# A change to a kernel

A Trainium2 kernel in raw Bass. Each change is traced through the code before it is run; then its result is given, and at the end why.

## The inputs

From the reference program:

~~~python
D_MODEL = 1024
BATCH = 1
SEQ = 1024
DEPTH = 2
GROUP_W = D_MODEL // 4
SSM_HEADS = 4
SSM_HEAD_DIM = GROUP_W // SSM_HEADS
SSM_GROUPS = 2
SSM_STATE = 128
SSM_CONV = 4
SSM_CHUNK = 128
SSM_XBC = GROUP_W + 2 * SSM_GROUPS * SSM_STATE
MLA_HEADS = 4
MLA_NOPE = 64
MLA_ROPE = 32
MLA_V = GROUP_W // MLA_HEADS
MLA_Q_RANK = 256
MLA_KV_RANK = 128
RET_HEADS = 4
RET_DK = 64
RET_DV = GROUP_W // RET_HEADS
RET_CHUNK = 128
NSA_HEADS = 4
NSA_DK = 64
NSA_DV = GROUP_W // NSA_HEADS
NSA_CMP_LEN = 32
NSA_CMP_STRIDE = 16
NSA_CMP_HID = 256
NSA_SLC_LEN = 64
NSA_TOPN = 16
NSA_WIN = 512
D_FF = 4 * D_MODEL
Q_BLOCK = 128
ROPE_THETA = 10000.0
EPS = 1e-5
NEG_INF = -1e30
FORCED_SCORE = 1e9
DEEPNORM_ALPHA = (2.0 * DEPTH) ** 0.25
DEEPNORM_BETA = (8.0 * DEPTH) ** -0.25
D_IN = sum(IN_SPLITS)
kernel_name = 'hybrid_ssd_mla_retention_nsa'
~~~

The reference program's inputs, by name, type and shape:

~~~text
x: float32 [1, 1024, 1024]
ln_emb_g: float32 [1024]
ln_emb_b: float32 [1024]
w_in: float32 [2, 1024, 3120]
conv_w: float32 [2, 4, 768]
conv_b: float32 [2, 768]
dt_bias: float32 [2, 4]
a_log: float32 [2, 4]
d_skip: float32 [2, 4]
ssm_norm_g: float32 [2, 256]
q_norm_g: float32 [2, 256]
w_uq: float32 [2, 256, 384]
kv_norm_g: float32 [2, 128]
w_ukv: float32 [2, 128, 512]
cmp_pe_k: float32 [2, 32, 64]
cmp_w1_k: float32 [2, 2048, 256]
cmp_w2_k: float32 [2, 256, 64]
cmp_pe_v: float32 [2, 32, 64]
cmp_w1_v: float32 [2, 2048, 256]
cmp_w2_v: float32 [2, 256, 64]
w_out: float32 [2, 1024, 1024]
ln1_g: float32 [2, 1024]
ln1_b: float32 [2, 1024]
w_mlp1: float32 [2, 1024, 4096]
w_mlp2: float32 [2, 4096, 1024]
ln2_g: float32 [2, 1024]
ln2_b: float32 [2, 1024]
~~~

## The kernel

This version passes the check below. Parts that the changes do not touch are left out, as marked.

~~~python
from collections import namedtuple
from contextlib import ExitStack, contextmanager
import numpy as np
import concourse.bass as bass
from concourse import mybir
F32 = mybir.dt.float32
F32R = mybir.dt.float32r
ACT = mybir.ActivationFunctionType
ALU = mybir.AluOpType
AX = mybir.AxisListType
P = 128
D = 1024
T = 1024
DEPTH = 2
NT = T // P
KT = D // P
GW = D // 4
# ... lines 18 to 24 left out
DFF = 4 * D
# ... lines 26 to 41 left out
Sum = namedtuple("Sum", "width need keys first score_T mask_T values dest gate add")
# ... lines 43 to 87 left out
def phase(nc, *names):
    first = min(nc.free_semaphores)
    sems = [nc.alloc_semaphore(n, num=first + i) for i, n in enumerate(names)]
# ... lines 91 to 107 left out
def level(nc, c, name):
    gap = (HALVES_AT - nc.sbuf_base) % 1024
    if gap:
        c.enter_context(nc.sbuf_tensor(f"{name}_room", [P, gap // 4], F32))
class Norm(namedtuple("Norm", "stats mv var rstd shift power gain bias")):
    pass
def norm_tiles(nc, c, tag):
    sb = lambda n, shape: c.enter_context(nc.sbuf_tensor(f"{tag}_{n}", shape, F32))
    return Norm(sb("stats", [P, NT, 2, 6]), sb("mv", [P, NT, 2]), sb("var", [P, NT]), sb("rstd", [P, NT]),
                sb("shift", [P, NT]), sb("power", [P, 1]), sb("gain", [P, D]), sb("bias", [P, D]))
def embed(nc, x, gain, bias, h, dtr, residual, hi, lo, ahead, ident, next_w):
    with ExitStack() as c:
        n = norm_tiles(nc, c, "emb")
        tr = c.enter_context(nc.psum_tensor("emb_tr", [P, 6, 512], F32))
        zp = c.enter_context(nc.psum_tensor("emb_zp", [P, 2, 512], F32))
        raw = first_columns_of(ahead.tile)
        whi, wlo = (c.enter_context(nc.sbuf_tensor(f"emb_{n}", [P, KT, FIRST], F32R)) for n in ("whi", "wlo"))
        s = c.enter_context(phase(nc, *(f"x_loaded{t}" for t in range(NT)), "gains_loaded", "power_set", "stats_ready", "moments_ready",
# ... lines 126 to 287 left out
FF = 2 * P
G = DFF // FF
Product = namedtuple("Product", "left right uses")
PLUS, MINUS = ALU.add, ALU.subtract
PRODUCTS = {
# ... lines 293 to 300 left out
def dense(nc, l, w, h, dtr, residual, blocks, hi, lo, ahead, ident, out_rows, next_w):
# ... lines 302 to 304 left out
    HT = NT // 2
    with ExitStack() as c:
        n1 = norm_tiles(nc, c, f"norm{l}")
        tr = c.enter_context(nc.psum_tensor(f"dense{l}_tr", [P, 4, 512], F32))
        acc = c.enter_context(nc.psum_tensor(f"dense{l}_acc", [P, 4, 512], F32))
        s = c.enter_context(phase(nc, "gains_loaded", "wo_loaded0", "wo_loaded1", "wo_loaded2", "wo_loaded3", "wo_hi", "wo_lo", "y_turned", "y_hi", "y_lo", "out_ready",
                                  "h_added", "power_set", "stats_ready", "moments_ready", "var_ready", "rstd_ready",
                                  "shift_ready", "centred", "scaled", "normed", "z_stored0", "z_stored1", "z_stored2", "h_loaded0", "h_loaded1",
                                  "z_turned", "tile_hi", "tile_lo", "sum_ready", "split_hi", "split_lo", "w1_loaded0", "w1_loaded1",
                                  "multiplied", "copied2", "copied5", "copied1", "relu12", "relu21", "ready12", "ready21",
                                  "e_ready", "read12", "read21", "f_ready", "read22", "read11", "ready22", "ready11", "blocks_ready",
                                  "blocks_stored0", "blocks_stored1", "a_loaded0", "a_loaded1", "a_loaded2", "w2_loaded0", "w2_loaded1", "w2_loaded2",
                                  "w2_summed", "chunk_hi", "chunk_lo", "chunk_done", "z_loaded", "down_added",
                                  "h_turned", "h_hi", "h_lo", "in_hi", "in_lo", "z_ready", "z_taken",
                                  *(f"h_stored{t}" for t in range(NT))))
        h_stored = [s.h_stored0, s.h_stored1, s.h_stored2, s.h_stored3, s.h_stored4, s.h_stored5, s.h_stored6, s.h_stored7]
        h_loaded, z_stored = [s.h_loaded0, s.h_loaded1], [s.z_stored0, s.z_stored1, s.z_stored2]
# ... lines 322 to 332 stand in the diff
        over = lambda n, shape, kb, dt=F32: nc.alloc_sbuf_tensor_at(f"mlp{l}_{n}", shape, dt, offset=wo_at + 1024 * kb)
        ring_high = over("ring_high", [P, 2, 2, 4, P], 0, F32R)
        sums = {i: over(f"sums{i}", [P, 2, 4, 512], kb, F32R) for i, kb in ((1, 8), (6, 24), (7, 40))}
        copy2, f = over("copy2", [P, 2, 512], 56), over("f", [P, 2, 512], 60)
        copy5, copy1 = (t[:].rearrange("p (b n) -> p b n", b=2) for t in (n1.gain, n1.bias))
        flat = h[:].rearrange("p t d -> p (t d)")
        stage = [flat[:, 7 * 512 * b:7 * 512 * (b + 1)].rearrange("p (i n) -> p i n", i=7) for b in range(2)]
        a12, a21 = flat[:, 14 * 512:15 * 512], flat[:, 15 * 512:16 * 512]
        z_tile = lambda t: h[:, t % 3, :]
        raw_z = lambda t: (h[:, 4 + t, :] if t < HT else h[:, 3, :] if t == HT else z_tile(t)).rearrange("p (b k n) -> p b k n", b=2, k=4)
        raw1 = [ahead.tile[:, 0:KT * FF].rearrange("p (k f) -> p k f", k=KT), raw_own[:].rearrange("p (k f) -> p k f", k=KT)]
        w1_v = w1.rearrange("(k p) f -> p k f", p=P)
        w1_block = lambda g, block: raw1[g % 2][:, 4 * block[1]:4 * block[1] + 4, P * block[0]:P * block[0] + P]
        order = [(g, i) for i in (2, 4, 5, 3, 1, 6, 7) for g in range(2)] + [(g, i) for g in range(2, G) for i in (2, 5, 4, 3, 1, 6, 7)]
        N = len(order)
        at = {gi: p for p, gi in enumerate(order)}
        ring = lambda p: ring_low[:, p % RING] if p % RING < 4 else ring_high[:, p % RING - 4]
        T_OF = {2: (0, 0), 4: (1, 0), 5: (1, 1), 3: (0, 1)}
        splits = [(kind, t) for t in range(5) for kind in ("tile", "left") if t < 4 or kind == "tile"]
        splits += [("tile", 5), ("tile", 6), ("left", 4), ("left", 5), ("tile", 7)]
        for first, i in ((6, 1), (8, 6), (10, 7)):
            splits += [("left", first), ("left", first + 1)] + [(i, t) for t in range(HT)]
        splits += [("left", p) for p in range(12, N)]
# ... lines 356 to 362 stand in the diff
                rows, tokens_ = T_OF[i]
                cut = lambda x: x[:, 4 * rows:4 * rows + 4, 512 * tokens_:512 * (tokens_ + 1)]
                return cut(hi), cut(lo)
            return sums[i][:, 0], sums[i][:, 1]
        def source(item):
            if item in sum_at:
                return temp_of(item)
            g, i = order[item[1]]
            return w1_block(g, PRODUCTS[i].left[0][0])
        def halves(item):
            kind, n = item
            if kind == "left":
                return ring(n)[:, 0], ring(n)[:, 1]
            if kind == "tile":
                cut = lambda x: x[:, 4:8, here(n)] if n < HT else x[:, 0:4, here(n)]
                return cut(hi), cut(lo)
            return sums[kind][:, 0, :, here(n)], sums[kind][:, 1, :, here(n)]
        def split_high(act, item):
            if item in sum_at:
                act.wait_ge(s.sum_ready, sum_at[item] + 1)
            if item[0] == "left":
                g, i = order[item[1]]
                act.wait_ge(w1_loaded[g % 2], 16 * (g // 2) + 16)
                if item[1] >= RING:
                    act.wait_ge(s.multiplied, item[1] - RING + 1)
            act.activation(halves(item)[0], source(item), ACT.Copy).then_inc(s.split_hi, 1)
        def split_low(dve, item):
            high, low = halves(item)
            dve.wait_ge(s.split_hi, split_at[item] + 1)
# ... lines 392 to 399 stand in the diff
                g, i = order[p]
                (a, b), op = PRODUCTS[i].left
                dve.wait_ge(w1_loaded[g % 2], 16 * (g // 2) + 16)
                dve.tensor_tensor(temp_of(("left", p)), w1_block(g, a), w1_block(g, b), op).then_inc(s.sum_ready, 1)
        def turn_banks(t):
            return (acc[:, 2, :], acc[:, 3, :]) if t == 6 else (tr[:, 2, :], tr[:, 3, :])
        by_rows = lambda bank: bank.rearrange("p (k n) -> p k n", k=4)
        def tile_highs(act, t):
            banks = [by_rows(b) for b in turn_banks(t)]
            own = 0 if t < HT else 1
# ... lines 410 to 412 left out
            if t > HT:
# ... lines 414 to 416 left out
        def tile_lows(dve, t):
            banks = [by_rows(b) for b in turn_banks(t)]
            own = 0 if t < HT else 1
            part = slice(4 * own, 4 * own + 4)
            dve.wait_ge(s.tile_hi, 2 * t + 1)
            dve.tensor_tensor(lo[:, part, here(t)], banks[own], hi[:, part, here(t)].bitcast(F32), MINUS).then_inc(s.tile_lo, 1)
            dve.wait_ge(s.tile_hi, 2 * t + 2)
            temp_free(dve, ("tile", t))
            dve.tensor_tensor(temp_of(("tile", t)), banks[1 - own], raw_z(t)[:, own], MINUS).then_inc(s.sum_ready, 1)
        def turn_z(pe, t):
# ... lines 427 to 431 left out
            elif t:
                before = 5 if t == 7 else t - 1
                pe.wait_ge(s.tile_lo, before + 1)
                pe.wait_ge(s.sum_ready, sum_at["tile", before] + 1)
            for half, bank in enumerate(turn_banks(t)):
# ... lines 437 to 513 left out
        def out_tensor(pe):
# ... lines 515 to 532 left out
            for k in range(KT):
                pe.wait_ge(s.wo_lo, k + 1)
                for t in range(2):
                    for half in range(2):
                        mm = products(t, half, k)
                        if k == KT - 1:
                            mm.then_inc(s.out_ready, 1)
                if 1 <= k < NT - 1:
                    turn_y(k + 1)
            for t in range(2, NT):
                pe.wait_ge(s.y_lo, 2 * t + 2)
                for half in range(2):
# ... lines 545 to 547 left out
                    mm.then_inc(s.out_ready, 1)
                turn_z(pe, t - 2)
        def out_scalar(act):
# ... lines 551 to 569 left out
            for t in range(2, NT - 1):
                tile_highs(act, t - 2)
                centre(act, t)
                split_high(act, ("tile", t - 2))
                if t < 6:
                    split_high(act, ("left", t - 2))
            tile_highs(act, 5)
            split_high(act, ("tile", 5))
# ... lines 578 to 586 stand in the diff
                    part = slice(4 * half, 4 * half + 4)
                    dve.wait_ge(s.y_hi, 2 * t + half + 1)
                    dve.tensor_tensor(lo[:, part, here(t)], tr[:, 2 * (t % 2) + half, :].rearrange("p (k n) -> p k n", k=4),
                                      hi[:, part, here(t)].bitcast(F32), ALU.subtract).then_inc(s.y_lo, 1)
            def add(t):
                for half in range(2):
# ... lines 593 to 595 left out
                    dve.wait_ge(s.out_ready, m + 1)
# ... lines 597 to 618 left out
            for t in range(2, NT - 1):
                add(t)
                shift(dve, t)
                tile_lows(dve, t - 2)
                gain(dve, t)
                bias(dve, t)
                split_low(dve, ("tile", t - 2))
                if t < 6:
                    left_sum(dve, t - 2)
                    split_low(dve, ("left", t - 2))
            add(NT - 1)
            tile_lows(dve, 5)
            shift(dve, NT - 1)
            split_low(dve, ("tile", 5))
            tile_lows(dve, 6)
# ... lines 634 to 642 stand in the diff
        in_ring = lambda n, shape, kb, dt=F32: nc.alloc_sbuf_tensor_at(f"mlp{l}_{n}", shape, dt, offset=ring_at + 1024 * kb)
# ... lines 644 to 652 stand in the diff
        sums_to = lambda n: sum(len(terms(i)) == 2 for i in range(n + 1))
        w2_v = w2.rearrange("(g f p) d -> f p g d", f=2, p=P)
        block_rows = lambda i: blocks[i - 1].rearrange("(k p) t -> p k t", p=P)
        banks = [[tr[:, b, :], acc[:, b, :], acc[:, 2 + b, :], tr[:, 2 + b, :]] for b in range(2)]
        uses = [PRODUCTS[i].uses for i in DOWN]
        added_to = lambda j, q: HT * sum(len(u) for u in uses[:j]) + (q + 1) * len(uses[j])
# ... lines 659 to 661 left out
        in_hi, in_lo = (nc.alloc_sbuf_tensor_at(f"mlp{l}_in{n}", [P, KT, FIRST], F32R, offset=wo_at + 1024 * 24 + 4 * KT * FIRST * i)
                        for i, n in enumerate(("hi", "lo")))
# ... lines 664 to 667 left out
        ADD_AT = {(j, q): CH * (j + 1) + (2 * q if j == 4 else q) for j in range(len(DOWN) - 1) for q in range(HT)}
        NORM_AT = {CH * 5 + 2 * q + 1: q for q in range(HT)}
        TURN_AT = {CH * 6 + 2 + q: q for q in range(HT)}
        HALF_AT = {CH * 6 + 3 + q: q for q in range(HT)}
# ... lines 672 to 680 left out
        with nc.Block() as block:
            @block.sync
            def _(sp):
                def store_blocks(g):
                    sp.wait_ge(s.blocks_ready, g + 1)
                    sp.dma_start(blocks[:, g * P:(g + 1) * P, :].rearrange("i p t -> p i t"), stage[g % 2]).then_inc(blocks_stored[g % 2], 16)
                def load_chunk(n):
# ... lines 688 to 690 left out
                    else:
                        sp.wait_ge(s.split_lo, len(splits))
                    if n == 1:
                        sp.wait_ge(s.f_ready, G)
                    if n == 2:
                        sp.wait_ge(s.multiplied, N)
# ... lines 697 to 699 left out
                    sp.dma_start(a_raw(n), block_rows(DOWN[j])[:, 2 * ch:2 * ch + 2, :]).then_inc(a_loaded[n % 3], 16)
                    for b, (rows, cols) in enumerate(terms(n)):
# ... lines 702 to 705 left out
                for g in range(G - 1):
                    if g + 2 < G:
                        sp.wait_ge(s.split_lo, split_at["left", at[g, 7]] + 1)
# ... lines 709 to 712 left out
                store_blocks(G - 1)
                for n in range(2, CHUNKS):
                    load_chunk(n)
                    if n == 5:
                        sp.wait_ge(s.blocks_stored0, 8 * G)
                        sp.wait_ge(s.blocks_stored1, 8 * G)
# ... lines 719 to 724 left out
                for t in range(NT):
                    sp.wait_ge(s.normed, NT + t + 1)
                    sp.dma_start(store_to[here(t), :], h[:, t, :]).then_inc(h_stored[t], 16)
                    if not last and t == HT:
# ... lines 729 to 738 left out
            def _(pe):
                def multiply(p):
                    g, i = order[p]
                    pe.wait_ge(s.split_lo, split_at["left", p] + 1)
                    if g < 2:
                        if i in (2, 5):
                            pe.wait_ge(s.tile_lo, HT if i == 2 else NT)
                        else:
                            pe.wait_ge(s.split_lo, split_at[("tile", HT - 1) if i == 4 else ("tile", NT - 1) if i == 3 else (i, HT - 1)] + 1)
                        if i in (1, 5):
                            pe.wait_ge(s.h_added, 2 * NT)
                        if i in (1, 6):
                            pe.wait_ge(s.sum_ready, sum_at["tile", NT - 1] + 1)
                            pe.wait_ge(s.tile_lo, NT)
                    elif i in (2, 5, 1, 6):
                        pe.wait_ge({2: s.read12, 5: s.read21, 1: s.read11, 6: s.read22}[i], g - 1)
# ... lines 755 to 758 left out
                    left, (xh, xl) = ring(p), right(i)
                    begin = i in (2, 5, 1, 6)
                    for k in range(4):
                        pe.matmul(bank, left[:, 0, k, :], xh[:, k, :], start=(begin and k == 0), stop=False, skip_group_check=True)
                        pe.matmul(bank, left[:, 0, k, :], xl[:, k, :], start=False, stop=False, skip_group_check=True)
                        mm = pe.matmul(bank, left[:, 1, k, :], xh[:, k, :], start=False, stop=(k == 3), skip_group_check=True)
                    mm.then_inc(s.multiplied, 1)
                def chunk_tile(n, q):
# ... lines 767 to 769 left out
                    if ch == 0:
                        if j >= 2:
                            pe.wait_ge(s.down_added, added_to(j - 2, q))
                        else:
                            for read in (s.read12, s.read21, s.read11, s.read22):
                                pe.wait_ge(read, G - 1 + j)
# ... lines 776 to 795 left out
                def project(t):
# ... lines 797 to 800 left out
                    else:
                        pe.wait_ge(s.down_added, added_to(len(DOWN) - 2, HT - 1))
# ... lines 803 to 809 left out
                for p in range(3, N):
                    multiply(p)
                for n in range(CHUNKS - 2):
                    pe.wait_ge(s.chunk_lo, 2 * n + 2)
                    for q in range(HT):
# ... lines 815 to 817 left out
                for q in range(HT):
# ... lines 819 to 822 left out
                if not last:
                    for t in range(HT):
                        project(t)
                        turn_h(NT + HT + t)
                    for t in range(HT, NT):
                        project(t)
            @block.scalar
            def _(act):
                def copy(p):
                    g, i = order[p]
                    act.wait_ge(s.multiplied, p + 1)
                    if i == 2:
                        if g >= 2:
                            act.wait_ge(s.read11, g - 1)
                        act.activation(copy2[:, g % 2, :], tr[:, g % 2, :], ACT.Copy).then_inc(s.copied2, 1)
                    elif i == 5:
# ... lines 839 to 843 left out
                    elif i == 1:
                        if g >= 2:
                            act.wait_ge(s.f_ready, g - 1)
                        act.activation(copy1[:, g % 2, :], acc[:, 2 + g % 2, :], ACT.Copy).then_inc(s.copied1, 1)
                def activate(g, i):
                    dst, bank, relu, ready = (a12, tr[:, g % 2, :], s.relu12, s.ready12) if i == 4 else (a21, acc[:, g % 2, :], s.relu21, s.ready21)
                    act.wait_ge(s.multiplied, at[g, i] + 1)
                    if g:
                        act.wait_ge(s.blocks_ready, g)
                    else:
                        act.wait_ge(s.sum_ready, sum_at[7, HT - 1] + 1)
                        for stored, n in zip(z_stored, (48, 48, 32)):
                            act.wait_ge(stored, n)
# ... lines 857 to 862 stand in the diff
                    else:
                        act.wait_ge(s.multiplied, N - 2 + n // 2)
                    act.wait_ge(a_loaded[n % 3], 16 * (n // 3) + 16)
                    act.activation(a_halves[n % 3][:, 0], a_raw(n), ACT.Copy).then_inc(s.chunk_hi, 1)
                    act.wait_ge(w2_loaded[n % 3], loads_to(n))
                    if len(terms(n)) == 2:
                        act.wait_ge(s.w2_summed, sums_to(n))
                    act.activation(w2_halves[n % 3][:, 0], w2_raw(n)[:, 0], ACT.Copy).then_inc(s.chunk_hi, 1)
                def take(t):
                    act.wait_ge(s.z_ready, t + 1)
                    act.wait_ge(h_stored[t], 16)
                    act.activation(h[:, t, GW:2 * GW], z_bank(t)[:, 0:GW], ACT.Copy)
                    act.activation(dtr[:, t, :], z_bank(t)[:, GW:FIRST], ACT.Copy).then_inc(s.z_taken, 1)
                def highs(m):
                    high_half(act, m, 0)
                    high_half(act, m, 1)
# ... lines 879 to 885 stand in the diff
                    split_high(act, ("left", first + 1))
                    for t in range(HT):
                        split_high(act, (i, t))
                        if n == 0 and t in (1, 3):
                            copy(at[t // 2, 5])
                        if n == 1 and t in (1, 3):
# ... lines 892 to 907 stand in the diff
                        chunk_highs(n + 2)
                    if n in NORM_AT:
                        centre(act, NT + NORM_AT[n])
                    if not last:
                        if n in HALF_AT:
# ... lines 913 to 919 left out
                for t in range(HT, NT):
                    centre(act, NT + t)
                    if not last:
                        if t > HT:
                            highs(NT + t - 1)
                        take(t - HT)
                if not last:
                    highs(2 * NT - 1)
                    for t in range(HT, NT):
                        take(t)
            @block.vector
            def _(dve):
# ... lines 932 to 938 left out
                    dve.tensor_tensor(copy2[:, g % 2, :], tr[:, g % 2, :], copy5[:, g % 2, :], MINUS).then_inc(s.read12, 1)
                def rest21(g):
                    dve.wait_ge(s.relu21, g + 1)
                    dve.tensor_tensor(f[:, g % 2, :], acc[:, g % 2, :], copy5[:, g % 2, :], MINUS).then_inc(s.read21, 1)
                def rest1(g):
# ... lines 944 to 951 stand in the diff
                    dve.wait_ge(s.f_ready, g + 1)
                    if g >= 2:
                        dve.wait_ge(blocks_stored[g % 2], 16 * (g // 2))
                    else:
                        for stored, n in zip(z_stored, (48, 48, 32)):
# ... lines 957 to 975 stand in the diff
                        (a, b), op = PRODUCTS[i].left
                        mm = dve.tensor_tensor(stage[g % 2][:, i - 1, :], part[a], part[b], op)
                    mm.then_inc(s.blocks_ready, 1)
                def collect(p):
                    g, i = order[p]
                    if g >= 2:
                        if i == 4:
                            gather(g)
                            rest12(g)
                        elif i == 3:
# ... lines 986 to 992 stand in the diff
                        rest1(g)
                        if g:
                            quarter22(g)
                    if i == 6 and g != 1:
# ... lines 997 to 1014 stand in the diff
                        dve.wait_ge(w2_loaded[n % 3], loads_to(n))
                        dve.tensor_tensor(w2_raw(n)[:, 0], w2_raw(n)[:, 0], w2_raw(n)[:, 1], op).then_inc(s.w2_summed, 1)
                def chunk_lows(n):
                    a, b = a_halves[n % 3], w2_halves[n % 3]
                    dve.wait_ge(s.chunk_hi, 2 * n + 1)
                    dve.tensor_tensor(a[:, 1], a_raw(n), a[:, 0].bitcast(F32), MINUS).then_inc(s.chunk_lo, 1)
                    dve.wait_ge(s.chunk_hi, 2 * n + 2)
                    dve.tensor_tensor(b[:, 1], w2_raw(n)[:, 0], b[:, 0].bitcast(F32), MINUS).then_inc(s.chunk_lo, 1)
                def add(j, q):
                    dve.wait_ge(s.chunk_done, tile_done(j, q))
                    dve.wait_ge(s.z_loaded, 16 * NT)
                    if j:
                        dve.wait_ge(s.down_added, added_to(j - 1, HT - 1))
                    for (tokens_, cols), op in uses[j]:
                        part = h[:, HT * tokens_ + q, 512 * cols:512 * (cols + 1)]
                        if any(quarter == (tokens_, cols) for u in uses[:j] for quarter, _ in u):
                            i = dve.tensor_tensor(part, part, banks[j % 2][q], op)
                        else:
                            i = dve.scalar_tensor_tensor(part, part, ALPHA, banks[j % 2][q], ALU.mult, op)
                        i.then_inc(s.down_added, 1)
                def lows(m):
# ... lines 1036 to 1057 stand in the diff
                        chunk_lows(n + 2)
                    for (j, q), where in ADD_AT.items():
                        if where == n:
                            add(j, q)
                            if j == 4:
                                dve.wait_ge(s.down_added, added_to(j, q))
# ... lines 1064 to 1078 left out
                for t in range(HT, NT):
                    add(len(DOWN) - 1, t - HT)
                    dve.wait_ge(s.down_added, added_to(len(DOWN) - 1, t - HT))
# ... lines 1082 to 1084 left out
                    if t > HT:
                        gain(dve, NT + t - 1)
                    shift(dve, NT + t)
                    if t > HT:
                        bias(dve, NT + t - 1)
                        if not last and t > HT + 1:
# ... lines 1091 to 1106 left out
def mixers(nc, l, proj, proj_T, tok, tab, w, ahead, ident, hi, lo, y, dtr):
# ... lines 1108 to 1116 left out
    slot_at = {place: UT + i for i, place in enumerate(places)}
# ... lines 1118 to 1124 left out
    with ExitStack() as c:
        sb = lambda n, shape, dt=F32: c.enter_context(nc.sbuf_tensor(f"{tag}_{n}", shape, dt))
# ... lines 1127 to 1133 left out
        y_ssd, z, y_ret, stage = (y[:, :, GW * i:GW * (i + 1)] for i in range(4))
# ... lines 1135 to 1157 left out
        acc = [c.enter_context(nc.psum_tensor(f"{tag}_acc{i}", [P, 512], F32)) for i in range(3)]
        newp, trp, rowsp, cbp, yp = (c.enter_context(nc.psum_tensor(f"{tag}_{n}", [P, 512], F32))
                                     for n in ("newp", "trp", "rowsp", "cbp", "yp"))
        s = c.enter_context(phase(nc, "loaded0", "loaded1", "first_hi", "first_lo", "whi_ready", "wlo_ready", "unit_done", "taken", "stored0", "stored1",
# ... lines 1162 to 1178 left out
        def chunk_at(unit, first, step, n=NT):
            t, j = divmod(unit - first, step)
            return (t, j) if 0 <= t < n else (None, None)
        with nc.Block() as block:
            @block.sync
            def _(sp):
# ... lines 1185 to 1188 left out
                def store(g, half):
                    sp.wait_ge(s.taken, unit_of(slot_at[g, 4 * half + 3]) + 1)
                    here = stage[:, 4 * half:4 * half + 4, :]
# ... lines 1192 to 1260 left out
            def _(pe):
# ... lines 1262 to 1311 left out
                def state_space(t, j):
# ... lines 1313 to 1326 left out
                    elif j == 1:
# ... lines 1328 to 1333 left out
                    elif j == 2:
# ... lines 1335 to 1355 left out
                def retention(t, j):
# ... lines 1357 to 1367 left out
                    elif j == 1:
# ... lines 1369 to 1388 left out
                    elif j == 2:
# ... lines 1390 to 1396 left out
                    elif j == 3:
# ... lines 1398 to 1423 left out
            def _(act):
# ... lines 1425 to 1444 left out
                def take(slot):
# ... lines 1446 to 1452 left out
                    if by_features(g):
                        act.activation(stage[:, t - 1:t + 1, :], acc[unit % 3][:].rearrange("p (a c) -> p a c", c=GW), ACT.Copy).then_inc(s.taken, 1)
                    else:
                        act.activation(stage[:, t, 0:n], acc[unit % 3][:, 0:n], ACT.Copy).then_inc(s.taken, 1)
                def state_space(t, j):
# ... lines 1458 to 1463 left out
                    elif j == 1:
                        act.wait_ge(s.e_masked, t + 1)
                        act.activation(E[:], E[:], ACT.Exp).then_inc(s.e_ready, 1)
                    elif j == 2:
# ... lines 1468 to 1470 left out
                def square(t):
                    act.wait_ge(s.y_gated, t + 1)
                    act.activation(junk[:], y_ssd[:, t, :], ACT.Square, accum_out=ss[:, t:t + 1]).then_inc(s.squared, 1)
                def retention(t, j):
# ... lines 1475 to 1480 left out
                    elif j == 2:
# ... lines 1482 to 1487 left out
                def ret_square(t):
# ... lines 1489 to 1491 left out
                    act.activation(off[:], heads(y_ret[:, t, :]), ACT.Square).then_inc(s.ret_squared, 1)
# ... lines 1493 to 1516 left out
                for unit in range(UT, R0 + RSTEP * (NT + 1)):
# ... lines 1518 to 1528 left out
                    if j == 1:
                        square(t)
# ... lines 1531 to 1537 left out
            def _(dve):
# ... lines 1539 to 1590 left out
                def state_space(t, j):
# ... lines 1592 to 1602 left out
                    elif j == 1:
# ... lines 1604 to 1612 left out
                    elif j == 2:
# ... lines 1614 to 1681 left out
                def retention(t, j):
                    if j == 1:
# ... lines 1684 to 1687 left out
                        for r, bank in enumerate((rowsp, cbp)):
# ... lines 1689 to 1691 left out
                    elif j == 2:
# ... lines 1693 to 1704 left out
                    elif j == 3:
# ... lines 1706 to 1738 left out
                for unit in range(UT, R0 + RSTEP * (NT + 1)):
# ... lines 1740 to 1744 left out
                    elif j == 2:
                        state_space_mean(t)
                    elif j == 3:
# ... lines 1748 to 1754 left out
                    elif j == 1:
                        retention_mean(t)
                    elif j == 3:
# ... lines 1758 to 1764 left out
def attention(nc, l, proj, proj_T, tok, tab, w, ahead, ident, y):
# ... lines 1766 to 1770 left out
    with ExitStack() as c:
        sb = lambda n, shape: c.enter_context(nc.sbuf_tensor(f"{tag}_{n}", shape, F32))
        sbr = lambda n, shape: c.enter_context(nc.sbuf_tensor(f"{tag}_{n}", shape, F32R))
# ... lines 1774 to 1777 left out
        for m, k in enumerate((k1, k2, k3), 1):
# ... lines 1779 to 1784 left out
        with ExitStack() as c1:
            sb1 = lambda n, shape: c1.enter_context(nc.sbuf_tensor(f"{tag}_{n}", shape, F32))
            ps1 = lambda n, shape: c1.enter_context(nc.psum_tensor(f"{tag}_{n}", shape, F32))
# ... lines 1788 to 1803 left out
            s = c1.enter_context(phase(nc, "gains_loaded", "weights_loaded", "c_loaded", "rope_loaded", "loaded", "squared", "summed", "meaned", "rooted", "filled",
# ... lines 1805 to 1809 left out
            with nc.Block() as block:
# ... lines 1811 to 1859 left out
                def _(pe):
                    def sum_squares(half):
# ... lines 1862 to 1869 left out
                        mm.then_inc(s.summed, 1)
# ... lines 1871 to 1905 left out
                def _(act):
                    def square(half):
                        for k in range(3):
                            act.activation(sq[:, HALF * half:HALF * (half + 1), k * P:(k + 1) * P], c_raw[half][:, k, :].rearrange("p (t n) -> p t n", n=P),
                                           ACT.Square).then_inc(s.squared, 1)
# ... lines 1911 to 1921 left out
                    square(0)
                    act.wait_ge(s.c_loaded, 16)
                    square(1)
# ... lines 1925 to 1930 left out
                def _(dve):
# ... lines 1932 to 1935 left out
                    def mean(half):
                        ts = slice(HALF * half, HALF * (half + 1))
                        dve.wait_ge(s.summed, half + 1)
                        for i, n in enumerate((QR, KVR)):
# ... lines 1940 to 1990 left out
        def cut(tiles, width, b):
            some_of = [tiles[part:part + 4] for part in range(0, len(tiles), 4)]
            cuts = []
            for part, some in enumerate(some_of):
# ... lines 1995 to 2009 left out
        def latent_sum(B, h):
            first = lambda kt: P * max(0, kt - 4 * B)
            def score_T(kt, out):
                keys, queries = tile_at(kt), slice(4 * P * B + first(kt), 4 * P * (B + 1))
                return [(out, kh[:, h, keys], q2[0:QD + H, h, queries]), (out, kl[:, h, keys], q2[0:QD, h, queries]),
                        (out, kh[0:QD, h, keys], q1[0:QD, h, queries])]
            mask_T = lambda kt: (slice(first(kt), first(kt) + P), masks[:, 1, :]) if kt >= 4 * B else None
            return Sum(P, 4 * B + 4, list(range(4 * B + 4)), first, score_T, mask_T, lambda kt: vm[:, kt, h, :],
# ... lines 2018 to 2029 left out
        steps = [(m, kt) for m, q in enumerate(sums) for kt in q.keys]
        ends = {n: m for n, (m, kt) in enumerate(steps) if kt == sums[m].keys[-1]}
        first_step = [min(n for n, (m, kt) in enumerate(steps) if sums[m].need > u) for u in range(UN)]
        N0 = first_step[NT]
        FIRST_HALF = first_step[4]
# ... lines 2035 to 2037 left out
        split_at = [FIRST_HALF + 6 + 2 * i if i < 4 else N0 + 2 + 2 * (i - 4) for i in range(NT)]
# ... lines 2039 to 2042 left out
        for need in sorted(set(first_step) - {0}):
            begin, stop = (MAX0 if need == N0 else begin), need - 3
            some = [(u, at) for u in range(UN) if first_step[u] == need for at in range(len(pieces[u]))]
            for n, (u, at) in enumerate(some):
                slot = begin + n * (stop - begin) // len(some)
                assert u < NT or slot > split_at[u - NT] + 1
# ... lines 2049 to 2052 left out
        RING = 4
        assert len(first_units) <= RING
        rows_of = lambda u: H if u < NT else NB * H
        m_rows = lambda u: q2[QD:QD + H, :, tile_at(u)] if u < NT else q2[0:NB * H, :, tile_at(u - NT)]
        with ExitStack() as c1:
            sb1 = lambda n, shape: c1.enter_context(nc.sbuf_tensor(f"{tag}_{n}", shape, F32))
            ps1 = lambda n, shape: c1.enter_context(nc.psum_tensor(f"{tag}_{n}", shape, F32))
            PT, sumT = sb1("PT", [P, 3, 512]), sb1("sumT", [HD + 1, 2, 512])
            parts = [sb1("parts_mla", [P, RING, H, 2]), sb1("parts_nsa", [P, RING, NB * H, 2])]
            negm, rows, scaled = sb1("negm", [P, RING, NB * H]), sb1("rows", [P, 2, H]), sb1("scaled", [P, 2, H, HD])
# ... lines 2063 to 2075 left out
            s = c1.enter_context(phase(nc, "parts_set", "scored", "part_max", "max_ready", "m_turned", "m_placed", "scored_T", "exp_ready",
# ... lines 2077 to 2083 left out
            with nc.Block() as block:
                @block.sync
                def _(sp):
                    def load_w1(piece):
                        if piece >= 2:
                            sp.wait_ge(s.w1_read, piece - 1)
                        for i, n in enumerate("kv"):
# ... lines 2091 to 2102 left out
                    for i, n in enumerate("kv"):
# ... lines 2104 to 2109 left out
                    for i, n in enumerate("kv"):
# ... lines 2111 to 2169 left out
                def _(pe):
                    def maxima(which):
                        for u, at in which:
# ... lines 2173 to 2186 left out
                            for h in range(nh):
                                here = S[:, m % 2, h * n:(h + 1) * n]
                                mm = pe.matmul(here, *max_operands(u, b, h0 + h, some), start=True, stop=True)
                                for a, kt in enumerate(some):
# ... lines 2191 to 2195 left out
                    def turn_maxima(u):
# ... lines 2197 to 2199 left out
                        pe.transpose(maxT[0:rows_of(u), 0:P], negm[:, u % RING, 0:rows_of(u)], ident[:]).then_inc(s.m_turned, 1)
                    def score_T(n):
# ... lines 2202 to 2206 left out
                        mask, width, c0 = q.mask_T(kt), q.width, q.first(kt)
                        passes = q.score_T(kt, ST[0:width, n % 2, c0:512])
                        for p, (here, lhsT, rhs) in enumerate(passes):
# ... lines 2210 to 2214 left out
                    def values(n):
                        m, kt = steps[n]
                        q = sums[m]
                        c0 = q.first(kt)
# ... lines 2219 to 2235 left out
                    def compress(j):
# ... lines 2237 to 2252 left out
                        elif at == CMP_STRIDE // 2 - 1:
# ... lines 2254 to 2288 left out
                def _(act):
# ... lines 2290 to 2303 left out
                    for n, (m, kt) in enumerate(steps):
# ... lines 2305 to 2307 left out
                        width, c0 = sums[m].width, sums[m].first(kt)
# ... lines 2309 to 2316 left out
                        if n in split_at:
                            query_highs(split_at.index(n))
# ... lines 2319 to 2330 left out
                def _(dve):
                    def maxima(which):
                        for u_, at in which:
# ... lines 2334 to 2338 left out
                            dve.tensor_reduce(parts[u_ // NT][:, u_ % RING, row0:row0 + nh, part],
# ... lines 2340 to 2343 left out
                    def join(u_):
                        dve.wait_ge(s.part_max, piece0[u_ + 1])
                        if u_ >= RING:
                            dve.wait_ge(s.m_turned, u_ - RING + 1)
                        dve.tensor_reduce(negm[:, u_ % RING, 0:rows_of(u_)], parts[u_ // NT][:, u_ % RING, :, :], AX.X, ALU.min).then_inc(s.max_ready, 1)
# ... lines 2349 to 2382 left out
                    for n in range(len(steps)):
# ... lines 2384 to 2409 left out
                        if n in split_at:
                            query_lows(split_at.index(n))
# ... lines 2412 to 2425 left out
def hybrid_layers(nc, a, tab, out):
# ... lines 2427 to 2430 left out
    blocks = nc.dram_tensor("blocks", (len(PRODUCTS), DFF // 2, T // 2), F32).ap()
    with ExitStack() as c:
        ident = c.enter_context(nc.sbuf_tensor("ident", [P, P], F32))
        dtr = c.enter_context(nc.sbuf_tensor("dtr", [P, NT, H], F32))
        h = c.enter_context(nc.sbuf_tensor("h", [P, NT, D], F32))
        ahead = Ahead(c.enter_context(nc.sbuf_tensor("ahead", [P, KT * (GW + H)], F32)), nc.alloc_semaphore("ahead"))
# ... lines 2437 to 2440 left out
        halves = lambda name: nc.sbuf_tensor(f"x_place_{name}", [P, 2, KT, T], F32)
# ... lines 2442 to 2449 left out
        for l, w in enumerate(weights):
# ... lines 2451 to 2459 left out
def kernel(**inputs):
# ... lines 2461 to 2465 left out
    dram = {n: nc.dram_tensor(n, v.shape, F32, kind="ExternalInput").ap() for n, v in (arrays | tables).items()}
    out = nc.dram_tensor("out", (1, T, D), F32, kind="ExternalOutput").ap()
# ... lines 2468 to 2470 left out
~~~

## The check

Each version is built for the chip and then run in the instruction-level simulator with its race detector on. The run must end, and the outputs must be finite and agree with the reference within bounds. A version can fail by a data race, a semaphore race, a deadlock, NaN or inf, wrong values, a read of memory that it has not written, or a refusal by the build. The simulator fills memory that was never written with NaN and refuses most reads of bytes that still belong to an earlier tile.

## Change 1, to the kernel above

~~~diff
--- before.py
+++ after.py
@@ -322,11 +322,11 @@
         wo_loaded = [s.wo_loaded0, s.wo_loaded1, s.wo_loaded2, s.wo_loaded3]
         w1_loaded, blocks_stored = [s.w1_loaded0, s.w1_loaded1], [s.blocks_stored0, s.blocks_stored1]
         a_loaded, w2_loaded = [s.a_loaded0, s.a_loaded1, s.a_loaded2], [s.w2_loaded0, s.w2_loaded1, s.w2_loaded2]
-        RING = 6
+        RING, TEMPS = 6, 3
         level(nc, c, f"mlp{l}")
         ring_at = nc.sbuf_base
         ring_low = c.enter_context(nc.sbuf_tensor(f"mlp{l}_ring_low", [P, 4, 2, 4, P], F32R))
-        temp = c.enter_context(nc.sbuf_tensor(f"mlp{l}_temp", [P, 2, 512], F32))
+        temp = c.enter_context(nc.sbuf_tensor(f"mlp{l}_temp", [P, TEMPS, 512], F32))
         raw_own = c.enter_context(nc.sbuf_tensor(f"mlp{l}_raw", [P, KT * FF], F32))
         wo_at = nc.sbuf_base
         wo_hi, wo_lo = (c.enter_context(nc.sbuf_tensor(f"out{l}_{n}", [P, KT, D], F32R)) for n in ("whi", "wlo"))
@@ -356,7 +356,7 @@
         split_at = {item: n for n, item in enumerate(splits)}
         summed = [item for item in splits if item[0] != "left" or PRODUCTS[order[item[1]][1]].left[1] is not None]
         sum_at = {item: n for n, item in enumerate(summed)}
-        temp_of = lambda item: temp[:, sum_at[item] % 2, :].rearrange("p (k n) -> p k n", k=4)
+        temp_of = lambda item: temp[:, sum_at[item] % TEMPS, :].rearrange("p (k n) -> p k n", k=4)
         here = lambda t: slice(t * P, (t + 1) * P)
         def right(i):
             if i in T_OF:
@@ -392,8 +392,8 @@
             dve.tensor_tensor(low, source(item), high.bitcast(F32), MINUS).then_inc(s.split_lo, 1)
         def temp_free(dve, item):
             n = sum_at[item]
-            if n >= 2:
-                dve.wait_ge(s.split_lo, split_at[summed[n - 2]] + 1)
+            if n >= TEMPS:
+                dve.wait_ge(s.split_lo, split_at[summed[n - TEMPS]] + 1)
         def left_sum(dve, p):
             if ("left", p) in sum_at:
                 temp_free(dve, ("left", p))
@@ -578,9 +578,6 @@
             centre(act, NT - 1)
             tile_highs(act, 6)
             split_high(act, ("tile", 6))
-            act.wait_ge(s.out_ready, 2 * NT)
-            split_high(act, ("left", 4))
-            split_high(act, ("left", 5))
         def out_vector(dve):
             def y_lows(t):
                 for half in range(2):
@@ -634,9 +631,6 @@
             gain(dve, NT - 1)
             bias(dve, NT - 1)
             split_low(dve, ("tile", 6))
-            for p in (4, 5):
-                left_sum(dve, p)
-                split_low(dve, ("left", p))
         DOWN = [5, 1, 4, 3, 7, 2, 6]
         CH = G // 2
         CHUNKS = CH * len(DOWN)
@@ -644,9 +638,9 @@
         pair = [P, 2, 2, 512]
         a_halves = [over("a0", pair, 0, F32R), over("a1", pair, 8, F32R), over("a2", pair, 24, F32R)]
         w2_halves = [in_ring("w20", pair, 0, F32R), over("w21", pair, 16, F32R), over("w22", pair, 32, F32R)]
-        a_own = [temp, in_ring("a_raw1", [P, 2, 512], 8), in_ring("a_raw2", [P, 2, 512], 12)]
+        a_own = [temp[:, 0:2, :], in_ring("a_raw1", [P, 2, 512], 8)[:], in_ring("a_raw2", [P, 2, 512], 12)[:]]
         w2_own = [raw_own, over("w2_raw1", [P, 2 * 2 * 512], 48), over("w2_raw2", [P, 2 * 2 * 512], 40)]
-        a_raw = lambda n: copy1 if n == 1 else a_own[n % 3][:]
+        a_raw = lambda n: copy1 if n == 1 else a_own[n % 3]
         w2_raw = lambda n: (ahead.tile[:, 0:2048] if n == 1 else w2_own[n % 3][:]).rearrange("p (b k n) -> p b k n", b=2, k=2)
         terms = lambda n: PRODUCTS[DOWN[n // CH]].right[0]
         loads_to = lambda n: 16 * sum(len(terms(i)) for i in range(n % 3, n + 1, 3))
@@ -857,6 +851,13 @@
                     act.activation(dst, bank, ACT.Relu).then_inc(relu, 1)
                     act.wait_ge(relu, g + 1)
                     act.activation(dst, dst, ACT.Square).then_inc(ready, 1)
+                def square(g, i):
+                    part = stage[g % 2][:, 3 if i == 6 else 2, :]
+                    read, ready = (s.read22, s.ready22) if i == 6 else (s.read11, s.ready11)
+                    act.wait_ge(read, g + 1)
+                    act.activation(part, part, ACT.Relu).then_inc(ready, 1)
+                    act.wait_ge(ready, 2 * g + 1)
+                    act.activation(part, part, ACT.Square).then_inc(ready, 1)
                 def chunk_highs(n):
                     if n >= 3:
                         act.wait_ge(s.chunk_done, done_to(n - 3))
@@ -879,7 +880,9 @@
                 out_scalar(act)
                 copy(0)
                 copy(1)
+                split_high(act, ("left", 4))
                 tile_highs(act, 7)
+                split_high(act, ("left", 5))
                 split_high(act, ("tile", 7))
                 for n, (first, i) in enumerate(((6, 1), (8, 6), (10, 7))):
                     split_high(act, ("left", first))
@@ -892,16 +895,28 @@
                             copy(at[t // 2, 1])
                 for p in range(6, N):
                     g, i = order[p]
-                    if p + RING < N:
-                        split_high(act, ("left", p + RING))
                     if g >= 2:
                         copy(p)
                         if i in (4, 3):
                             activate(g, i)
-                    elif (g, i) in ((0, 1), (1, 7)):
-                        activate(g, 4)
-                        activate(g, 3)
-                chunk_highs(0)
+                        elif i == 2:
+                            if g == 2:
+                                square(1, 6)
+                            square(g - 1, 7)
+                    elif (g, i) == (0, 1):
+                        activate(0, 4)
+                        activate(0, 3)
+                    elif (g, i) == (1, 7):
+                        square(0, 7)
+                        activate(1, 4)
+                        activate(1, 3)
+                    if i == 7 and g != 1:
+                        square(g, 6)
+                    if p + RING < N:
+                        split_high(act, ("left", p + RING))
+                    if p == N - 2:
+                        chunk_highs(0)
+                square(G - 1, 7)
                 chunk_highs(1)
                 for n in range(CHUNKS):
                     if n + 2 < CHUNKS:
@@ -944,8 +959,6 @@
                     dve.wait_ge(s.copied1, g + 1)
                     dve.wait_ge(s.read21, g + 1)
                     dve.tensor_tensor(f[:, g % 2, :], f[:, g % 2, :], copy1[:, g % 2, :], PLUS).then_inc(s.f_ready, 1)
-                def square(part, ready):
-                    dve.scalar_tensor_tensor(part, part, 0.0, part, ALU.max, ALU.mult).then_inc(ready, 1)
                 def quarter22(g):
                     part = stage[g % 2][:, 3, :]
                     dve.wait_ge(s.multiplied, at[g, 6] + 1)
@@ -957,19 +970,15 @@
                             dve.wait_ge(stored, n)
                         dve.wait_ge(s.z_turned, NT)
                     dve.tensor_tensor(part, tr[:, 2 + g % 2, :], f[:, g % 2, :], PLUS).then_inc(s.read22, 1)
-                    dve.wait_ge(s.read22, g + 1)
-                    square(part, s.ready22)
                 def quarter11(g):
                     part = stage[g % 2][:, 2, :]
                     dve.wait_ge(s.multiplied, at[g, 7] + 1)
                     dve.wait_ge(s.read12, g + 1)
                     dve.tensor_tensor(part, acc[:, 2 + g % 2, :], copy2[:, g % 2, :], PLUS).then_inc(s.read11, 1)
-                    dve.wait_ge(s.read11, g + 1)
-                    square(part, s.ready11)
                 def block_sums(g):
                     part = {(0, 0): stage[g % 2][:, 2, :], (1, 1): stage[g % 2][:, 3, :], (0, 1): a12, (1, 0): a21}
-                    dve.wait_ge(s.ready22, g + 1)
-                    dve.wait_ge(s.ready11, g + 1)
+                    dve.wait_ge(s.ready22, 2 * g + 2)
+                    dve.wait_ge(s.ready11, 2 * g + 2)
                     dve.wait_ge(s.ready12, g + 1)
                     dve.wait_ge(s.ready21, g + 1)
                     for i in (1, 2, 5, 6, 7):
@@ -986,7 +995,11 @@
                             rest21(g)
                         elif i == 1:
                             rest1(g)
+                        elif i == 5:
+                            block_sums(g - 1)
                     elif (g, i) in ((0, 1), (1, 7)):
+                        if g:
+                            block_sums(0)
                         gather(g)
                         rest12(g)
                         rest21(g)
@@ -997,18 +1010,18 @@
                         quarter22(g)
                     elif i == 7:
                         quarter11(g)
-                        block_sums(g)
-                def both_tokens(i):
-                    (a, b), op = PRODUCTS[i].right
-                    for t in range(HT):
+                def sum_of(item):
+                    kind, t = item
+                    if kind == "left":
+                        left_sum(dve, t)
+                    elif kind == "tile":
+                        tile_lows(dve, t)
+                    else:
+                        (a, b), op = PRODUCTS[kind].right
                         first, second = raw_z(a[1] * HT + t)[:, a[0]], raw_z(b[1] * HT + t)[:, b[0]]
                         dve.wait_ge(s.tile_hi, 2 * (HT + t) + 2)
-                        dve.wait_ge(s.out_ready, 2 * NT)
-                        temp_free(dve, (i, t))
-                        dve.tensor_tensor(temp_of((i, t)), first, second, op).then_inc(s.sum_ready, 1)
-                        if t:
-                            split_low(dve, (i, t - 1))
-                    split_low(dve, (i, HT - 1))
+                        temp_free(dve, item)
+                        dve.tensor_tensor(temp_of(item), first, second, op).then_inc(s.sum_ready, 1)
                 def chunk_sum(n):
                     if len(terms(n)) == 2:
                         op = PRODUCTS[DOWN[n // CH]].right[1]
@@ -1036,22 +1049,25 @@
                     low_half(dve, m, 0)
                     low_half(dve, m, 1)
                 out_vector(dve)
-                tile_lows(dve, 7)
-                split_low(dve, ("tile", 7))
-                for first, i in ((6, 1), (8, 6), (10, 7)):
-                    for p in (first, first + 1):
-                        left_sum(dve, p)
-                        split_low(dve, ("left", p))
-                    both_tokens(i)
+                sum_of(("left", 4))
+                sum_of(("left", 5))
+                for n in range(split_at["tile", 7], split_at["left", 12]):
+                    sum_of(splits[n])
+                    split_low(dve, splits[n - 2])
                 for p in range(6, N):
                     if p + RING < N:
-                        left_sum(dve, p + RING)
+                        n = split_at["left", p + RING]
+                        sum_of(splits[n])
+                        split_low(dve, splits[n - 2])
+                    elif p + RING < N + 2:
+                        split_low(dve, ("left", p + RING - 2))
+                    if p == N - 1:
+                        chunk_sum(0)
+                        chunk_lows(0)
                     collect(p)
-                    if p + RING < N:
-                        split_low(dve, ("left", p + RING))
-                for n in range(2):
-                    chunk_sum(n)
-                    chunk_lows(n)
+                chunk_sum(1)
+                chunk_lows(1)
+                block_sums(G - 1)
                 for n in range(CHUNKS):
                     if n + 2 < CHUNKS:
                         chunk_sum(n + 2)
~~~

### Trace

1. The hunks, in order.
 - `TEMPS = 3`: `temp` grows from [P, 2, 512] to [P, 3, 512]; everything after it moves by 2 KiB.
 - `temp_of` and `temp_free` count modulo 3 instead of 2.
 - `out_scalar`: loses `wait_ge(s.out_ready, 2 * NT)` and the highs of left 4 and 5.
 - `out_vector`: loses the sums and lows of left 4 and 5.
 - `a_own`: now holds APs, the first being `temp[:, 0:2, :]`.
 - ScalarE gets `square` (Relu, then Square in place on `stage`; `ready22`/`ready11` count two per g).
 - ScalarE loop: left 4 and 5 go around `tile_highs(7)`, `split_high` moves after copies and activations, and `chunk_highs(0)` moves to p = N-2.
 - VectorE: its squares go away; `block_sums` waits for 2g+2 and runs one group later.
 - VectorE: `both_tokens` becomes `sum_of`; sums now run two splits ahead of lows; chunk 0 moves to p = N-1.

2. Constants. G = 4096/256 = 16. The first 14 entries of `order` take i in (2,4,5,3,1,6,7), each for g = 0 and 1: p 0,1 is i=2; 2,3 is 4; 4,5 is 5; 6,7 is 3; 8,9 is 1; 10,11 is 6; p=12 is (0,7) and p=13 is (1,7). From p=14 each g takes (2,5,4,3,1,6,7), so p=14 is (2,2). N = 14 + 14·7 = 112. The end of the special part of `splits` is ..., left 10, left 11, (7,0)..(7,3), left 12, left 13, left 14, ...

3. Space. Printed tensors: ident 512, dtr 128, h 32768, ahead 8320, one x_place 65536, norm tiles about 8768, ring_low 16384, temp 6144, raw 8192, wo pair 65536: 212288 bytes, against about 208 KiB. `level` adds a gap below 1024 set by HALVES_AT, whose line is left out, and further allocations may be left out. If x_place starts at 41728, the gap is 448 and the total 212736, which fits. This cannot be decided here; it stays a small build risk.

4. Is `ring_high` (left 4, 5), which lies over `wo_hi`, still safe without the `out_ready` wait? ScalarE now runs `copy(0)` and `copy(1)` first, and `copy` has `act.wait_ge(s.multiplied, p + 1)`. The Trainium skill's TensorE page states that MATMULs start and complete in program order, so a multiply issued after the out-projection covers its reads. The line placing `out_tensor(pe)` before `multiply(0)` is left out; the printed lines leave nothing against it. VectorE waits for `out_ready` up to 16 in `add(NT - 1)`.

5. Do three temps suffice for a lead of two? At split n the lows issued reach n-3, and `temp_free` asks for the summed item three back, whose split index is at most n-3. That wait is always met by lows already issued. Left 4, left 5 and tile 7 need tile lows issued inside `out_vector`. Closed.

6. Squares. `square(g, 6)` waits for `read22` g+1, then uses `ready` 2g+1 between Relu and Square; `block_sums` waits for 2g+2. VectorE reaches `block_sums(0)` at p=13, after quarter22(0) and quarter11(0) at p=10 and 12; ScalarE runs square(0,6) at p=12 and square(0,7) at p=13 before activate(1). The counts agree. Both operands are `stage` in SBUF, legal for ScalarE.

7. Early chunk 0. `a0` lies over `ring_high`, last read by p=106 and 107; `w20` lies over ring slots 0 and 1, last read by p=108 and 109. ScalarE waits for `multiplied` N-2 = 110, which covers all four. `temp` is loaded only after `split_lo` reaches `len(splits)`; the last lows, left 110 and 111, come at p=106 and 107. Closed.

8. Does running sums ahead of lows disturb the reload of the raw W1 blocks? `raw1` has two buffers, so g=2 overwrites g=0. SP has, for g=0, `sp.wait_ge(s.split_lo, split_at["left", at[g, 7]] + 1)` under `if g + 2 < G`, ahead of the load of group 2. With at[0,7] = 12, it waits for the low of left 12.

9. VectorE by hand. The first loop ends at n = split_at["left", 12] - 1, item (7,3), with the low of (7,1). Then:
 - p=6: sum of left 12, low of (7,2).
 - p=7: sum of left 13, low of (7,3).
 - p=8: n is left 14, so `sum_of(splits[n])` runs first, then `split_low(dve, splits[n - 2])`, the low of left 12.

10. Does the sum of left 14 wait for the load? `left_sum(14)`: order[14] = (2,2), and the line is `dve.wait_ge(w1_loaded[g % 2], 16 * (g // 2) + 16)` with g=2, so w1_loaded0 >= 32. Group 0 gives 16; the rest comes only with the load of g=2. Is product 2 in `sum_at`? `block_sums` unpacks `(a, b), op = PRODUCTS[i].left` for i in (1, 2, 5, 6, 7), so its left has two terms and an operator; the sum is real.

11. The circle: VectorE stands at the sum of left 14 until W1 group 2 is loaded; SP issues that load only after `split_lo` counts left 12; that increment stands later on VectorE's in-order queue. Can `split_lo` reach that value otherwise? Only `split_low` increments it, one per item, all on VectorE. The lines between SP's wait and `store_blocks(G - 1)` are left out, but they stand behind the wait. Loading group 2 before it would overwrite group 0's raw data still needed for left 12.

12. Was it open before? The old loop issued left 12's low at p=6, before left 14's sum at p=8. In later groups at[g,7] and at[g+2,2] are eight apart, so a lead of two is harmless there; only the interleaved first pair puts them exactly two apart.

13. Weighing: the cycle holds on every schedule and is met in the first layer, at p=8. The space total is the only earlier possible failure, and it appears to fit. The forecast is a hang.

Verdict before the run: it deadlocks (chance of passing: 4 in 100).

### Result

The version deadlocked.

~~~text
DeadlockException: Deadlock detected!
simulate(): machine quiescent with 15 timeline(s) still parked — deadlock:
  Core 0: SP waits for DVE, DVE waits for SP.
  Core 0: SP is stuck at I-7683 (DMACopy, kernel.py:478): split_lo (Sem132) is 32 and must be >= 33. DVE I-13795 (TensorTensor, kernel.py:392) would add 1, but comes 1 instruction after I-13793, where DVE is stuck; 231 more instructions would add t
~~~

## Trying a fix

Steps 9 to 11 found this fault. The message's SP wait for `split_lo` 33 is left 12, split 32; DVE is stuck at I-13793, just before I-13795, that low's increment. The message is cut after "would add t". Only this low must precede left 14's sum.

~~~diff
--- before.py
+++ after.py
@@ -1058,6 +1058,10 @@
                     if p + RING < N:
                         n = split_at["left", p + RING]
+                        low_first = n - 2 == split_at["left", at[0, 7]]
+                        if low_first:
+                            split_low(dve, splits[n - 2])
                         sum_of(splits[n])
-                        split_low(dve, splits[n - 2])
+                        if not low_first:
+                            split_low(dve, splits[n - 2])
                     elif p + RING < N + 2:
                         split_low(dve, ("left", p + RING - 2))
~~~

At p=8 the low of left 12 now comes first; its high stands at ScalarE's p=6, so SP reaches 33 and can load group 2. Elsewhere the lead of two stays. Temps, counts and space are unchanged. The risk is a later fault hidden until now: the delayed `block_sums`, the ScalarE squares or the early chunk 0. Their printed waits close, so a pass is likely. Chance of passing: 83 in 100.

The patched version passed the check.

The run confirms that the cycle is gone and that no fault it hid fails the check; the patched version was not run on a chip. The printed part of the message does not show what I-13793 waits for; that it is left 14's sum is read from the code, and the patch, which moves only the low of left 12 ahead of that sum, bears it out. The patch cures the fault. It cuts the lead from two splits to one at p=8 alone, where the load needs the low first. "Only this low" is loose: 33 is a count, but the 32 earlier lows already stood ahead. No other printed place needs mending: at[1,7] and at[3,2] are eight apart.

## Why change 1 failed

The increments that a reload's gate counts must not stand behind an instruction that waits for that reload, on their own in-order queue or through the waits of another engine. The rule is in the code's waits, with the Trainium skill's strict FIFO for VectorE; a chip would hang too. Before the change, each left item's low ran in the same trip as its sum, so the gate's low came two trips before the sum that needs the reload.

The trace in hindsight. Steps 8 to 12 decided it, and they hold. Step 3's space doubt is settled: the build finished, with the same buffers. Step 4 rested on the unseen placing of `out_tensor(pe)`, step 7 partly on an unseen condition in `load_chunk`, step 8 on the unseen load lines. The patched version, which differs for steps 4 to 7 only in the order at p=8, shows no fault there in the simulator.

To carry over. When a change lets an in-order engine run sums some places ahead of the lows that free their source, check that the lead is shorter than the shortest distance, in the interleaved opening too, between the last use of a buffer and the first use of its reload.
